# A change to a kernel

A Trainium2 kernel in Tile. Each change is traced through the code before it is run; then its result is given, and at the end why.

## The inputs

From the reference program:

~~~python
D_MODEL = 1024
BATCH = 1
SEQ = 1024
DEPTH = 2
N_MIXERS = 2
N_ATTN_LAYERS = (DEPTH + 1) // 2
N_HGRN_LAYERS = DEPTH // 2
ATTN_HEAD_DIM = 64
ATTN_HEADS = D_MODEL // ATTN_HEAD_DIM
DILATED_PATTERNS = ((128, 1), (512, 4), (2048, 16))
N_GROUPS = len(DILATED_PATTERNS)
ROPE_THETA = 10000.0
HGRN_EXPAND = 128
HGRN_HEADS = D_MODEL // HGRN_EXPAND
HGRN_DK = HGRN_EXPAND
HGRN_DV = D_MODEL // HGRN_HEADS
HGRN_CHUNK = 64
D_FF = 4 * D_MODEL
LN_EPS = 1e-5
RMS_EPS = 1e-6
DEEPNORM_ALPHA = (2 * DEPTH) ** 0.25
DEEPNORM_BETA = (8 * DEPTH) ** -0.25
kernel_name = 'hybrid_dilated_attn_hgrn2_deepnorm'
F32 = jnp.float32
_drawn_inputs = setup_inputs
def setup_inputs(seed: int = 0) -> dict:
    key = jax.random.key(seed)
    ks = jax.random.split(key, 13)
    d_attn_in = N_GROUPS * 3 * ATTN_HEADS * ATTN_HEAD_DIM
    d_attn_out = ATTN_HEADS * ATTN_HEAD_DIM
    d_hgrn_in = 2 * HGRN_HEADS * HGRN_DK + HGRN_HEADS * HGRN_DV
    d_hgrn_out = HGRN_HEADS * HGRN_DV
    nrm = lambda k, shape, scale: jax.random.normal(k, shape, F32) * scale
    return {
        'x': nrm(ks[0], (BATCH, SEQ, D_MODEL), 1.0),
        'attn_w_in': nrm(ks[1], (N_ATTN_LAYERS, D_MODEL, d_attn_in), D_MODEL ** -0.5),
        'attn_w_out': nrm(ks[2], (N_ATTN_LAYERS, d_attn_out, D_MODEL), d_attn_out ** -0.5 * DEEPNORM_BETA),
        'hgrn_w_in': nrm(ks[3], (N_HGRN_LAYERS, D_MODEL, d_hgrn_in), D_MODEL ** -0.5),
        'hgrn_w_out': nrm(ks[4], (N_HGRN_LAYERS, d_hgrn_out, D_MODEL), d_hgrn_out ** -0.5 * DEEPNORM_BETA),
        'hgrn_norm_g': 1.0 + nrm(ks[5], (N_HGRN_LAYERS, d_hgrn_out), 0.02),
        'lb_logits': nrm(ks[6], (DEPTH, HGRN_HEADS * HGRN_DK), 0.1),
        'ln_mix_g': 1.0 + nrm(ks[7], (DEPTH, D_MODEL), 0.02),
        'ln_mix_b': nrm(ks[8], (DEPTH, D_MODEL), 0.02),
        'ln_ffn_g': 1.0 + nrm(ks[9], (DEPTH, D_MODEL), 0.02),
        'ln_ffn_b': nrm(ks[10], (DEPTH, D_MODEL), 0.02),
        'ffn_w_up': nrm(ks[11], (DEPTH, D_MODEL, D_FF), D_MODEL ** -0.5),
        'ffn_w_down': nrm(ks[12], (DEPTH, D_FF, D_MODEL), D_FF ** -0.5 * DEEPNORM_BETA),
    }
def setup_inputs(seed=0):
    import zlib
    import numpy as np
    out = dict(_drawn_inputs(seed))
    spreads = {}
    factors = {'hgrn_norm_g': 60.239, 'lb_logits': 8.0}
    for name, (base, spread) in spreads.items():
        noise = np.random.default_rng([zlib.crc32(name.encode()), seed]).standard_normal(out[name].shape)
        drawn = base * np.exp(spread * noise) if base else spread * noise
        out[name] = __import__('jax').numpy.asarray(drawn.astype(out[name].dtype))
    for name, factor in factors.items():
        out[name] = (out[name] * factor).astype(out[name].dtype)
    return out
~~~

## The kernel

This version passes the check below.

~~~python
import math
from contextlib import ExitStack
import concourse.bass as bass
import concourse.tile as tile
from concourse import mybir
from concourse.masks import make_identity
from concourse._compat import with_exitstack
F32 = mybir.dt.float32
F32R = mybir.dt.float32r
U8 = mybir.dt.uint8
AF = mybir.ActivationFunctionType
ALU = mybir.AluOpType
AX = mybir.AxisListType
P = 128
D = 1024
S = 1024
NK = D // P
HD = 64
NPAIR = 8
DIL = (1, 4, 16)
NG = 3
FF = 4096
NFF = FF // P
ALPHA = 4 ** 0.25
LN_EPS = 1e-5
RMS_EPS = 1e-6
CH = 64
NCH = S // CH
NSLOT = 30
@with_exitstack
def trunk_kernel(
    ctx: ExitStack,
    tc: tile.TileContext,
    x: bass.AP,
    xT: bass.AP,
    w_attn: bass.AP,
    w_attn_out: bass.AP,
    w_hgrn: bass.AP,
    w_hgrn_out: bass.AP,
    hgrn_g: bass.AP,
    lb_logits: bass.AP,
    ln_mix_g: bass.AP,
    ln_mix_b: bass.AP,
    ln_ffn_g: bass.AP,
    ln_ffn_b: bass.AP,
    w_up: bass.AP,
    w_down: bass.AP,
    cos_t: bass.AP,
    sin_t: bass.AP,
    masks: bass.AP,
    cmask: bass.AP,
    smask: bass.AP,
    out: bass.AP,
):
    nc = tc.nc
    cp = ctx.enter_context(tc.tile_pool(name="cp", bufs=1))
    xp = ctx.enter_context(tc.tile_pool(name="xp", bufs=1))
    up = ctx.enter_context(tc.tile_pool(name="up", bufs=NSLOT))
    wp = ctx.enter_context(tc.tile_pool(name="wp", bufs=3))
    sp = ctx.enter_context(tc.tile_pool(name="sp", bufs=4))
    ps = ctx.enter_context(tc.tile_pool(name="ps", bufs=1, space=bass.MemoryType.PSUM))
    dp = ctx.enter_context(tc.tile_pool(name="dp", bufs=1, space=bass.MemoryType.DRAM))
    def U(name, dt=F32):
        return up.tile([P, 1024], dt, name=name, tag="u")
    def bank(tag, name):
        return ps.tile([P, 512], F32, name=name, tag=tag, bufs={"mm": 3, "s": 2, "pt": 2, "o": 1}[tag])
    def small(shape, name, bufs=4):
        return sp.tile(shape, F32, name=name, tag=name, bufs=bufs)
    act = nc.scalar.activation
    nc.scalar.preload_act_table_set("natural_log_exp_and_others")
    ident = cp.tile([P, P], F32, name="ident")
    make_identity(nc, ident)
    eps_ln = cp.tile([P, 1], F32, name="eps_ln")
    nc.gpsimd.memset(eps_ln, LN_EPS)
    eps_rms = cp.tile([P, 1], F32, name="eps_rms")
    nc.gpsimd.memset(eps_rms, RMS_EPS)
    one = cp.tile([P, 1], F32, name="one")
    nc.gpsimd.memset(one, 1.0)
    def split(raw, hi, lo):
        act(hi, raw, AF.Copy)
        nc.vector.tensor_sub(lo, raw, hi.bitcast(F32))
    def w_load(ap, name):
        raw = U(name + "r")
        nc.sync.dma_start(raw, ap)
        hi = U(name + "h", F32R)
        lo = U(name + "l", F32R)
        split(raw, hi, lo)
        return hi, lo
    def new_xT(half, name):
        return (xp.tile([P, NK, 512], F32R, name=f"{name}h{half}", tag=f"xh{half}"),
                xp.tile([P, NK, 512], F32R, name=f"{name}l{half}", tag=f"xl{half}"))
    def proj(w, xs):
        wh = w[0].rearrange("p (k c) -> p k c", c=P)
        wl = w[1].rearrange("p (k c) -> p k c", c=P)
        o = bank("mm", "pmm")
        for k in range(NK):
            nc.tensor.matmul(o, wh[:, k], xs[0][:, k], start=k == 0, stop=False)
            nc.tensor.matmul(o, wh[:, k], xs[1][:, k], start=False, stop=False)
            nc.tensor.matmul(o, wl[:, k], xs[0][:, k], start=False, stop=k == NK - 1)
        return o
    def rows(ps_t, a, w, t, dm, ks, start, stop):
        n = len(ks)
        for i, k in enumerate(ks):
            ah, al = a[k]
            wh, wl = w[k]
            c = slice(dm * 512, dm * 512 + 512)
            nc.tensor.matmul(ps_t, ah(t), wh[:, c], start=start and i == 0, stop=False)
            nc.tensor.matmul(ps_t, ah(t), wl[:, c], start=False, stop=False)
            nc.tensor.matmul(ps_t, al(t), wh[:, c], start=False, stop=stop and i == n - 1)
    def bcast_rows(ap, name):
        t = U(name)
        nc.sync.dma_start(t, ap.rearrange("(o d) -> o d", o=1).broadcast_to([P, D]))
        return t
    def ln_math(z, gB, bB):
        st = small([P, 2, 6], "lnst")
        for i in range(2):
            nc.vector.bn_stats(st[:, i], z[:, i * 512:(i + 1) * 512])
        mv = small([P, 2], "lnmv")
        nc.vector.bn_aggr(mv, st)
        w = small([P, 4], "lnw")
        act(w[:, 0:1], mv[:, 1:2], AF.Ln, bias=eps_ln)
        act(w[:, 1:2], w[:, 0:1], AF.Exp, scale=-0.5)
        r = w[:, 1:2]
        nc.vector.tensor_scalar(w[:, 2:3], mv[:, 1:2], LN_EPS, r, op0=ALU.add, op1=ALU.mult)
        nc.vector.tensor_scalar(w[:, 2:3], w[:, 2:3], r, -0.5, op0=ALU.mult, op1=ALU.mult)
        nc.vector.tensor_scalar(w[:, 3:4], w[:, 2:3], 1.5, r, op0=ALU.add, op1=ALU.mult)
        nb = small([P, 1], "lnnb")
        nc.vector.tensor_scalar(nb, mv[:, 0:1], w[:, 3:4], -1.0, op0=ALU.mult, op1=ALU.mult)
        act(z, z, AF.Identity, bias=nb, scale=w[:, 3:4])
        nc.vector.tensor_mul(z, z, gB)
        nc.gpsimd.tensor_add(z, z, bB)
    def ln_tr(t, z, xs):
        hi, lo = xs[t // 4]
        c = slice((t % 4) * P, (t % 4) * P + P)
        for j in range(2):
            pt = bank("pt", "lnpt")
            for i in range(4):
                k = j * 4 + i
                nc.tensor.transpose(pt[:, i * P:(i + 1) * P], z[:, k * P:(k + 1) * P], ident)
            pv = pt.rearrange("p (k c) -> p k c", c=P)
            act(hi[:, j * 4:j * 4 + 4, c], pv, AF.Copy)
            nc.vector.tensor_sub(lo[:, j * 4:j * 4 + 4, c], pv, hi[:, j * 4:j * 4 + 4, c].bitcast(F32))
    def attention():
        cosT = U("cosT")
        sinT = U("sinT")
        xs = []
        for h in range(2):
            xs.append(new_xT(h, "x"))
        w0 = []
        for h in range(2):
            for kk in range(4):
                raw = U("xraw")
                nc.sync.dma_start(raw, xT[h, :, kk * 1024:(kk + 1) * 1024])
                split(raw.rearrange("p (k c) -> p k c", c=512), xs[h][0][:, kk * 2:kk * 2 + 2],
                      xs[h][1][:, kk * 2:kk * 2 + 2])
                if h == 0 and kk == 0:
                    w0.append(w_load(w_attn[0], "w"))
        nc.sync.dma_start(cosT, cos_t)
        nc.sync.dma_start(sinT, sin_t)
        mask = cp.tile([P, 384], F32, name="mask")
        nc.sync.dma_start(mask, masks)
        ml = cp.tile([P, 2, NG, 256], F32, name="ml")
        nc.gpsimd.memset(ml, 1.0)
        fdram = dp.tile([2 * NPAIR, NG, S], F32, name="fdram")
        mdram = dp.tile([4, 2, NG * 4, S], F32, name="mdram")
        units = [(qd * 2 + pl, g) for qd in range(4) for pl in range(2) for g in range(NG)]
        blocks = []
        for (pr, g) in units:
            for t in range(3):
                blocks.append((g * 3 + t) * NPAIR + pr)
        loaded = {}
        def prefetch(i):
            if i < len(blocks) and i not in loaded:
                loaded[i] = w0[0] if i == 0 else w_load(w_attn[blocks[i]], "w")
        def cls(tl, g):
            d = DIL[g]
            return tl if d == 1 else tl.rearrange("p (r n) -> p n r", r=d)
        def nat(ap, g):
            d = DIL[g]
            return ap if d == 1 else ap.rearrange("p (n r) -> p n r", r=d)
        def rope(e, g, nm):
            rot = U("rot")
            for b4 in range(4):
                o = (b4 ^ 1) * 32
                nc.sync.dma_start(rot[b4 * 32:b4 * 32 + 32, :], e[o:o + 32, :])
            qT = U(nm)
            nc.vector.tensor_mul(cls(qT, g), nat(e, g), nat(cosT, g))
            nc.gpsimd.tensor_mul(rot, rot, sinT)
            nc.vector.tensor_add(cls(qT, g), cls(qT, g), nat(rot, g))
            return qT
        def pieces(pr, g, qT, kT, vT, og, sS):
            hc = g * 4 + (pr % 2) * 2
            st = {}
            def has_prev(b):
                return (g == 0 and b > 0) or (g == 1 and b % 2 == 1)
            def vtrans():
                vn = U("vn")
                for j in range(2):
                    pt = bank("pt", "vpt")
                    for i in range(4):
                        b = j * 4 + i
                        nc.tensor.transpose(pt[:, i * P:(i + 1) * P], vT[:, b * P:(b + 1) * P], ident)
                    nc.vector.tensor_copy(vn[:, j * 512:(j + 1) * 512], pt)
                st["vn"] = vn
            def qk(b0):
                sb = [bank("s", "s").rearrange("p (b k) -> p b k", b=2) for _ in range(2)]
                for j in range(2):
                    b = b0 + j
                    prev = has_prev(b)
                    n = 256 if prev else 128
                    k0 = (b - 1 if prev else b) * P
                    for h in range(2):
                        nc.tensor.matmul(sb[h][:, j, :n], qT[h * HD:(h + 1) * HD, b * P:(b + 1) * P],
                                         kT[h * HD:(h + 1) * HD, k0:k0 + n], start=True, stop=True,
                                         skip_group_check=True)
                for j in range(2):
                    b = b0 + j
                    prev = has_prev(b)
                    n = 256 if prev else 128
                    m = mask[:, 0:256] if prev else (mask[:, 256:384] if g == 2 else mask[:, 128:256])
                    p = wp.tile([P, 2, 256], F32, name="p", tag="p")
                    for h in range(2):
                        nm = sS[:, 0, hc + h, b:b + 1]
                        nc.vector.tensor_tensor_reduce(p[:, h, :n], sb[h][:, j, :n], m, -0.125, 3.0e38,
                                                       op0=ALU.add, op1=ALU.min, accum_out=nm)
                    for h in range(2):
                        act(p[:, h, :n], p[:, h, :n], AF.Exp, bias=sS[:, 0, hc + h, b:b + 1], scale=-1.0,
                            accum_out=sS[:, 1, hc + h, b:b + 1])
                    st["p", b] = p
            def ptr(b):
                p = st.pop(("p", b))
                nb = 2 if has_prev(b) else 1
                pt = bank("pt", "ppt")
                for h in range(2):
                    for i in range(nb):
                        nc.tensor.transpose(pt[:, (h * nb + i) * P:(h * nb + i + 1) * P],
                                            p[:, h, i * P:(i + 1) * P], ident)
                pts = wp.tile([P, 512], F32, name="pts", tag="pts")
                if b % 2:
                    nc.vector.tensor_copy(pts[:, :2 * nb * P], pt[:, :2 * nb * P])
                else:
                    act(pts[:, :2 * nb * P], pt[:, :2 * nb * P], AF.Copy)
                st["pt", b] = pts
            def pv(b):
                if b % 4 == 0:
                    st["o"] = bank("o", "o")
                o = st["o"]
                pts = st.pop(("pt", b))
                nb = 2 if has_prev(b) else 1
                for i in range(nb):
                    kb = b - nb + 1 + i
                    for h in range(2):
                        nc.tensor.matmul(o[h * HD:(h + 1) * HD, (b % 4) * P:(b % 4 + 1) * P],
                                         st["vn"][:, kb * P + h * HD:kb * P + (h + 1) * HD],
                                         pts[:, (h * nb + i) * P:(h * nb + i + 1) * P],
                                         start=i == 0, stop=i == nb - 1, skip_group_check=True)
                if b % 4 == 3:
                    hb = b // 4
                    d = DIL[g]
                    if d == 1:
                        act(og[:, hb * 512:(hb + 1) * 512], o, AF.Copy)
                    else:
                        r = d // 2
                        act(og.rearrange("p (n r) -> p r n", r=d)[:, hb * r:(hb + 1) * r, :],
                            o.rearrange("p (r n) -> p r n", r=r), AF.Copy)
            return [
                [vtrans, lambda: qk(0)],
                [lambda: ptr(0), lambda: ptr(1), lambda: qk(2)],
                [lambda: pv(0), lambda: pv(1), lambda: ptr(2), lambda: ptr(3), lambda: qk(4)],
                [lambda: pv(2), lambda: pv(3), lambda: ptr(4), lambda: ptr(5), lambda: qk(6)],
                [lambda: pv(4), lambda: pv(5), lambda: ptr(6), lambda: ptr(7)],
                [lambda: pv(6), lambda: pv(7)],
            ]
        def combine_tr(qd, sS):
            pt = bank("pt", "mpt")
            for w in range(2):
                nc.tensor.transpose(pt[:96, w * P:(w + 1) * P], sS[:, w].rearrange("p a b -> p (a b)"), ident)
            sr = wp.tile([96, 256], F32, name="sr", tag="p")
            nc.vector.tensor_copy(sr, pt[:96, 0:256])
            for w in range(2):
                nc.sync.dma_start(mdram[qd, w].rearrange("a (b q) -> (a b) q", q=P), sr[:, w * P:(w + 1) * P])
            for g in range(NG):
                d = DIL[g]
                n = 256 // d
                for w in range(2):
                    for i in range(4):
                        dst = ml[32 * i:32 * i + 4, w, g, :]
                        src = mdram[qd, w, g * 4:g * 4 + 4, :]
                        if d == 1:
                            nc.sync.dma_start(dst, src[:, i * 256:(i + 1) * 256])
                        else:
                            nc.sync.dma_start(dst.rearrange("p (r n) -> p r n", r=d),
                                              src.rearrange("p (r n) -> p r n", r=d)[:, :, i * n:(i + 1) * n])
        def combine(qd, ogs, oN):
            def cv(tl, g):
                d = DIL[g]
                return tl if d == 1 else tl.rearrange("p (r n) -> p n r", r=d)
            m = ml[:, 0]
            l = ml[:, 1]
            v = nc.vector
            mn = wp.tile([P, 256], F32, name="mn", tag="p")
            v.tensor_tensor(nat(mn, 1), nat(m[:, 0], 1), cv(m[:, 1], 1), op=ALU.min)
            v.tensor_tensor(nat(mn, 2), nat(mn, 2), cv(m[:, 2], 2), op=ALU.min)
            for g in range(NG):
                v.tensor_sub(cv(m[:, g], g), nat(mn, g), cv(m[:, g], g))
            act(m, m, AF.Exp)
            v.tensor_mul(l, l, m)
            den = wp.tile([P, 256], F32, name="den", tag="p")
            v.tensor_add(nat(den, 1), nat(l[:, 0], 1), cv(l[:, 1], 1))
            v.tensor_add(nat(den, 2), nat(den, 2), cv(l[:, 2], 2))
            v.reciprocal(den, den)
            for g in range(NG):
                v.tensor_mul(nat(l[:, g], g), cv(m[:, g], g), nat(den, g))
            for q in range(4):
                nc.sync.dma_start(fdram[qd * 4:qd * 4 + 4, :, q * 256:(q + 1) * 256], l[32 * q:32 * q + 4])
            for pl in range(2):
                h0 = qd * 4 + pl * 2
                acc = ogs[pl][0]
                for g in range(NG):
                    fb = U("fb")
                    for h in range(2):
                        nc.sync.dma_start(fb[h * HD:(h + 1) * HD, :],
                                          fdram[h0 + h, g:g + 1, :].broadcast_to([HD, S]))
                    eng = nc.gpsimd if g == 1 else nc.vector
                    eng.tensor_mul(ogs[pl][g], ogs[pl][g], fb)
                nc.vector.tensor_add(acc, acc, ogs[pl][2])
                nc.vector.tensor_add(acc, acc, ogs[pl][1])
                oN.append(acc)
        oN = []
        fill = None
        tail = None
        prefetch(0)
        ui = 0
        for qd in range(4):
            sS = small([P, 2, NG * 4, 8], "stats", 2)
            ogs = [[None] * NG for _ in range(2)]
            for pl in range(2):
                pr = qd * 2 + pl
                for g in range(NG):
                    es = []
                    res = []
                    for t in range(3):
                        bi = ui * 3 + t
                        prefetch(bi + 1)
                        w = loaded[bi]
                        e = U("e" if t < 2 else "vT")
                        for h in range(2):
                            o = proj(w, xs[h])
                            if t < 2:
                                act(e[:, h * 512:(h + 1) * 512], o, AF.Copy)
                            else:
                                d = DIL[g]
                                if d == 1:
                                    act(e[:, h * 512:(h + 1) * 512], o, AF.Copy)
                                else:
                                    n = 512 // d
                                    act(e.rearrange("p (r n) -> p n r", r=d)[:, h * n:(h + 1) * n, :],
                                        o.rearrange("p (n r) -> p n r", r=d), AF.Copy)
                            if fill is not None:
                                for f in fill[t * 2 + h]:
                                    f()
                        res.append(rope(e, g, "qT" if t == 0 else "kT") if t < 2 else e)
                        del loaded[bi]
                    if tail is not None:
                        for f in tail:
                            f()
                        tail = None
                    ogs[pl][g] = U("og")
                    fill = pieces(pr, g, *res, ogs[pl][g], sS)
                    ui += 1
            tail = [lambda qd=qd, sS=sS: combine_tr(qd, sS), lambda qd=qd, ogs=ogs: combine(qd, ogs, oN)]
        return oN, fill, tail
    def outproj_ln(w_dram, oN, fill, tail, resid, gB_ap, bB_ap, name):
        a = {}
        w = {}
        xo = [new_xT(h, name + "o") for h in range(2)]
        def split_k(k, h):
            split(oN[k][:, h * 512:(h + 1) * 512], xo[h][0][:, k], xo[h][1][:, k])
        for k in range(NK):
            a[k] = (lambda t, k=k: xo[t // 4][0][:, k, (t % 4) * P:(t % 4) * P + P],
                    lambda t, k=k: xo[t // 4][1][:, k, (t % 4) * P:(t % 4) * P + P])
        for h in range(2):
            for k in range(6):
                if h == 0:
                    w[k] = w_load(w_dram[k], "wo")
                split_k(k, h)
        z = []
        step = 0
        NA = 6
        for t in range(8):
            zt = U("z")
            nc.sync.dma_start(zt, resid(t))
            z.append(zt)
        for t in range(NA):
            for dm in range(2):
                o = bank("mm", "pmm")
                rows(o, a, w, t, dm, range(6), True, True)
                c = slice(dm * 512, dm * 512 + 512)
                nc.vector.scalar_tensor_tensor(z[t][:, c], z[t][:, c], ALPHA, o, op0=ALU.mult, op1=ALU.add)
                if step < len(fill):
                    for f in fill[step]:
                        f()
                step += 1
                if step == len(fill):
                    for f in tail:
                        f()
                    for k in (6, 7):
                        w[k] = w_load(w_dram[k], "wo")
        for h in range(2):
            for k in (6, 7):
                split_k(k, h)
        gB = bcast_rows(gB_ap, "gB")
        bB = bcast_rows(bB_ap, "bB")
        xn = [None, None]
        def tr(t):
            if xn[t // 4] is None:
                xn[t // 4] = new_xT(t // 4, name + "n")
            ln_tr(t, z[t], xn)
        lag = {5: (0, 1), 6: (2, 3), 7: (4, 5)}
        for t in range(8):
            for dm in range(2):
                o = bank("mm", "pmm")
                c = slice(dm * 512, dm * 512 + 512)
                if t < NA:
                    rows(o, a, w, t, dm, (6, 7), True, True)
                    nc.vector.tensor_add(z[t][:, c], o, z[t][:, c])
                else:
                    rows(o, a, w, t, dm, range(8), True, True)
                    nc.vector.scalar_tensor_tensor(z[t][:, c], z[t][:, c], ALPHA, o, op0=ALU.mult, op1=ALU.add)
            ln_math(z[t], gB, bB)
            for u in lag.get(t, ()):
                tr(u)
        xn[1] = xn[1] or new_xT(1, name + "n")
        return z, xn, [lambda: tr(6), lambda: tr(7)]
    def ffn(li, z, xs, late, gB_ap, bB_ap, last):
        wu, wd, hs = {}, {}, {}
        def pre_up(f):
            if f < NFF and f not in wu:
                wu[f] = w_load(w_up[li, f], "wu")
        def pre_down(f):
            if f < NFF and f not in wd:
                wd[f] = w_load(w_down[li, f], "wd")
        def up_evac(f, h, o):
            if h == 0:
                hs[f] = (U("hh", F32R), U("hl", F32R))
            hh, hl = hs[f]
            c = slice(h * 512, (h + 1) * 512)
            r = wp.tile([P, 512], F32, name="r", tag="p")
            act(r, o, AF.Relu)
            nc.gpsimd.tensor_mul(r, r, r)
            act(hh[:, c], r, AF.Copy)
            nc.vector.tensor_sub(hl[:, c], r, hh[:, c].bitcast(F32))
        def up_pair(f0, by_half):
            order = [(f, h) for h in range(2) for f in (f0, f0 + 1)] if by_half else \
                    [(f, h) for f in (f0, f0 + 1) for h in range(2)]
            for f, h in order:
                pre_up(f)
                pre_up(f + 1)
                up_evac(f, h, proj(wu[f], xs[h]))
                if late:
                    late.pop(0)()
            for f in (f0, f0 + 1):
                del wu[f]
        cnt = [0]
        def down(fs, first, done=None):
            a = {}
            for f in fs:
                hh, hl = hs.pop(f)
                a[f] = (lambda t, hh=hh: hh[:, t * P:(t + 1) * P], lambda t, hl=hl: hl[:, t * P:(t + 1) * P])
            w = {f: wd.pop(f) for f in fs}
            for t in range(8):
                for dm in range(2):
                    o = bank("s" if cnt[0] % 2 else "pt", "pdn")
                    cnt[0] += 1
                    rows(o, a, w, t, dm, fs, True, True)
                    c = slice(dm * 512, dm * 512 + 512)
                    if first:
                        nc.vector.scalar_tensor_tensor(z[t][:, c], z[t][:, c], ALPHA, o, op0=ALU.mult, op1=ALU.add)
                    else:
                        nc.vector.tensor_add(z[t][:, c], o, z[t][:, c])
                if done is not None:
                    done(t)
        gB = bB = None
        xn = [None, None]
        def tr(t):
            if xn[t // 4] is None:
                xn[t // 4] = new_xT(t // 4, f"f{li}n")
            ln_tr(t, z[t], xn)
        def done(t):
            ln_math(z[t], gB, bB)
            if last:
                nc.sync.dma_start(out[t * P:(t + 1) * P, :], z[t])
            else:
                nc.sync.dma_start(x3d[t * P:(t + 1) * P, :], z[t])
                if t >= 2:
                    tr(t - 2)
        up_pair(0, True)
        ng = NFF // 2
        for i in range(ng - 2):
            pre_down(2 * i)
            pre_down(2 * i + 1)
            up_pair(2 * i + 2, False)
            down([2 * i, 2 * i + 1], i == 0)
        for f in range(NFF - 4, NFF):
            pre_down(f)
        gB = bcast_rows(gB_ap, "gB")
        bB = bcast_rows(bB_ap, "bB")
        up_pair(NFF - 2, False)
        down(list(range(NFF - 4, NFF)), False, done)
        return xn, [lambda: tr(6), lambda: tr(7)]
    def hgrn_consts():
        lg = cp.tile([P, 2, 8], F32, name="lg")
        nc.sync.dma_start(lg, lb_logits)
        cc = {}
        def c8(name):
            cc[name] = cp.tile([P, 8], F32, name="hc_" + name)
            return cc[name]
        v = nc.vector
        mx = c8("mx")
        v.tensor_tensor(mx, lg[:, 0], lg[:, 1], op=ALU.max)
        e = cp.tile([P, 2, 8], F32, name="hc_e")
        for i in range(2):
            v.tensor_sub(e[:, i], lg[:, i], mx)
        act(e, e, AF.Exp)
        den = c8("den")
        v.tensor_add(den, e[:, 0], e[:, 1])
        v.reciprocal(den, den)
        for i in range(2):
            v.tensor_mul(e[:, i], e[:, i], den)
        lb = c8("lb")
        v.tensor_add(lb, e[:, 0], e[:, 1])
        v.tensor_sub(lb, lb, e[:, 0])
        oml = c8("oml")
        v.tensor_scalar(oml, lb, -1.0, 1.0, op0=ALU.mult, op1=ALU.add)
        def safe_ln(src, name):
            t = c8(name)
            v.tensor_scalar(t, src, 1e-18, None, op0=ALU.max)
            act(t, t, AF.Ln)
            return t
        def cut(t, src, name):
            m = c8(name)
            v.tensor_scalar(m, src, 0.0, None, op0=ALU.is_gt)
            v.tensor_mul(t, t, m)
            v.tensor_scalar(m, m, -1.0, 1e30, op0=ALU.add, op1=ALU.mult)
            v.tensor_add(t, t, m)
        A = safe_ln(lb, "A")
        cut(A, lb, "Am")
        C = safe_ln(oml, "C")
        dd = c8("dd")
        v.tensor_scalar(dd, oml, -1.0, 1.0, op0=ALU.mult, op1=ALU.add)
        iz = c8("iz")
        v.tensor_scalar(iz, dd, 0.0, None, op0=ALU.is_equal)
        v.tensor_scalar(dd, dd, 1e-30, None, op0=ALU.max)
        v.reciprocal(dd, dd)
        v.tensor_mul(dd, dd, lb)
        v.tensor_mul(C, C, dd)
        v.tensor_mul(iz, iz, lb)
        v.tensor_sub(C, C, iz)
        cut(C, oml, "Cm")
        CA = c8("CA")
        v.tensor_sub(CA, C, A)
        g = cp.tile([P, 8], F32, name="hg")
        nc.sync.dma_start(g, hgrn_g)
        cm = cp.tile([P, 512], U8, name="cm")
        cmf = wp.tile([P, 512], F32, name="cmf", tag="p")
        nc.sync.dma_start(cmf, cmask)
        v.tensor_copy(cm, cmf)
        return A, C, CA, g, cm
    def hgrn(xs, late, consts):
        A, C, CA, gT, cm = consts
        aTt = U("aT")
        nc.gpsimd.memset(aTt, 0.0)
        aTs = [aTt[:, 0:512], aTt[:, 512:1024]]
        sm = U("smask")
        nc.sync.dma_start(sm, smask)
        order = [(hd, t) for hd in range(8) for t in (1, 0, 2)]
        loaded = {}
        def prefetch(i):
            if i < len(order) and i not in loaded:
                hd, t = order[i]
                loaded[i] = w_load(w_hgrn[t * 8 + hd], "w")
        def head_pieces(hd, kd, kd2, qd, vT, dec, oNt):
            st = {}
            def trans(src, name):
                d = U(name)
                for j in range(2):
                    pt = bank("pt", "hpt")
                    for i in range(4):
                        b = j * 4 + i
                        nc.tensor.transpose(pt[:, i * P:(i + 1) * P], src[:, b * P:(b + 1) * P], ident)
                    act(d[:, j * 512:(j + 1) * 512], pt, AF.Copy)
                st[name] = d
            def amat(j):
                s = bank("s", "as")
                for i in range(4):
                    t = j * 4 + i
                    nc.tensor.matmul(s[:, i * P:(i + 1) * P], kd[:, t * P:(t + 1) * P], qd[:, t * P:(t + 1) * P],
                                     start=True, stop=True, skip_group_check=True)
                nc.vector.copy_predicated(aTs[j], cm, s)
            def kv(j):
                if j == 0:
                    st["S"] = [U("stA"), U("stB")]
                kb = [bank("s", "kvps") for _ in range(2)]
                cs = [c for c in range(j * 8, j * 8 + 8) if c < NCH - 1]
                for c in cs:
                    r = slice((c % 2) * CH, (c % 2) * CH + CH)
                    t = c // 2
                    nc.tensor.matmul(kb[c % 2][:, (t % 4) * P:(t % 4 + 1) * P], st["k2n"][r, t * P:(t + 1) * P],
                                     st["vn"][r, t * P:(t + 1) * P], start=True, stop=True, skip_group_check=True)
                for c in cs:
                    dst = state(c + 1)
                    kvc = kb[c % 2][:, (c // 2 % 4) * P:(c // 2 % 4 + 1) * P]
                    if c == 0:
                        nc.vector.tensor_copy(dst, kvc)
                    else:
                        nc.vector.scalar_tensor_tensor(dst, state(c), dec[:, c:c + 1], kvc,
                                                       op0=ALU.mult, op1=ALU.add)
            def state(c):
                return st["S"][c // 8][:, (c % 8) * P:(c % 8 + 1) * P]
            def omat(j):
                o = bank("o", "ho")
                for i in range(4):
                    t = j * 4 + i
                    cs = slice(i * P, (i + 1) * P)
                    nc.tensor.matmul(o[:, cs], aTs[j][:, cs], st["vn"][:, t * P:(t + 1) * P],
                                     start=True, stop=False, skip_group_check=True)
                    for c in (2 * t, 2 * t + 1):
                        if c == 0:
                            continue
                        nc.tensor.matmul(o[(c % 2) * CH:(c % 2) * CH + CH, cs], qd[:, c * CH:(c + 1) * CH],
                                         state(c), start=False, stop=c % 2 == 1, skip_group_check=True)
                sq = wp.tile([P, 512], F32, name="sq", tag="p")
                act(sq, o, AF.Square)
                w = small([P, 4, 4], "rms")
                nc.vector.tensor_reduce(w[:, 0], sq.rearrange("p (t e) -> p t e", e=P), axis=AX.X, op=ALU.add)
                nc.vector.tensor_scalar(w[:, 0], w[:, 0], 1.0 / P, RMS_EPS, op0=ALU.mult, op1=ALU.add)
                act(w[:, 1], w[:, 0], AF.Ln)
                act(w[:, 1], w[:, 1], AF.Exp, scale=-0.5)
                nc.vector.tensor_mul(w[:, 2], w[:, 0], w[:, 1])
                nc.vector.tensor_mul(w[:, 2], w[:, 2], w[:, 1])
                nc.vector.tensor_scalar(w[:, 2], w[:, 2], -0.5, 1.5, op0=ALU.mult, op1=ALU.add)
                nc.vector.tensor_mul(w[:, 3], w[:, 2], w[:, 1])
                on = wp.tile([P, 512], F32, name="on", tag="pts")
                nc.vector.tensor_mul(on.rearrange("p (t e) -> p t e", e=P), o.rearrange("p (t e) -> p t e", e=P),
                                     w[:, 3].unsqueeze(2).broadcast_to([P, 4, P]))
                st["on", j] = on
            def otr(j):
                on = st.pop(("on", j))
                pt = bank("pt", "opt")
                for i in range(4):
                    nc.tensor.transpose(pt[:, i * P:(i + 1) * P], on[:, i * P:(i + 1) * P], ident)
                act(oNt[:, j * 512:(j + 1) * 512], pt, AF.Identity, scale=gT[:, hd:hd + 1])
            return [
                [lambda: trans(vT, "vn"), lambda: trans(kd2, "k2n")],
                [lambda: amat(0), lambda: amat(1)],
                [lambda: kv(0)],
                [lambda: kv(1), lambda: omat(0)],
                [lambda: omat(1)],
                [lambda: otr(0)],
                [lambda: otr(1)],
            ]
        oN = []
        pend = []
        prefetch(0)
        n = 0
        for hd in range(8):
            e = {}
            slots = [(t, h) for t in (1, 0, 2) for h in range(2)]
            if hd == 0:
                slots = [(t, h) for h in range(2) for t in (1, 0, 2)]
                for i in range(3):
                    prefetch(i)
            seen = set()
            cur = {}
            for t, h in slots:
                bi = hd * 3 + (1, 0, 2).index(t)
                prefetch(bi)
                prefetch(bi + 1)
                if t not in e:
                    e[t] = U(("qe", "ze", "vTh")[t])
                o = proj(loaded[bi], xs[h])
                act(e[t][:, h * 512:(h + 1) * 512], o, AF.Copy)
                if pend:
                    for f in pend.pop(0):
                        f()
                if late:
                    late.pop(0)()
                if h == 1 and t == 1:
                    z = e[1]
                    a1 = U("a1")
                    act(a1, z, AF.Abs)
                    act(a1, a1, AF.Exp, scale=-1.0)
                    act(a1, a1, AF.Ln, bias=one)
                    ls = U("ls")
                    nc.vector.scalar_tensor_tensor(ls, z, 0.0, a1, op0=ALU.min, op1=ALU.subtract)
                    nc.vector.scalar_tensor_tensor(z, z, 0.0, a1, op0=ALU.max, op1=ALU.add)
                    act(a1, ls, AF.Abs, bias=CA[:, hd:hd + 1])
                    act(a1, a1, AF.Exp, scale=-1.0)
                    act(a1, a1, AF.Ln, bias=one)
                    nc.vector.tensor_scalar(ls, ls, C[:, hd:hd + 1], A[:, hd:hd + 1], op0=ALU.add, op1=ALU.max)
                    nc.vector.tensor_add(ls, ls, a1)
                    nc.vector.tensor_tensor_scan(a1, sm, ls, 0.0, op0=ALU.mult, op1=ALU.add)
                    b = a1
                    bl = b.rearrange("p (c i) -> p c i", i=CH)[:, :, CH - 1:CH]
                    nc.gpsimd.tensor_add(z, z, b)
                    act(ls, z, AF.Exp, bias=C[:, hd:hd + 1], scale=-1.0)
                    zv = z.rearrange("p (c i) -> p c i", i=CH)
                    nc.vector.tensor_tensor(zv, bl.broadcast_to([P, NCH, CH]), zv, op=ALU.subtract)
                    act(z, z, AF.Exp, bias=C[:, hd:hd + 1])
                    dec = small([P, NCH], "dec", 2)
                    act(dec, bl.rearrange("p c i -> p (c i)"), AF.Exp)
                    cur.update(kd=ls, kd2=z, dec=dec, b=b)
                if h == 1 and t == 0:
                    q = e[0]
                    a3 = U("a3")
                    act(a3, q, AF.Abs)
                    act(a3, a3, AF.Exp, scale=-1.0)
                    act(a3, a3, AF.Ln, bias=one)
                    nc.vector.scalar_tensor_tensor(a3, q, 0.0, a3, op0=ALU.min, op1=ALU.subtract)
                    nc.gpsimd.tensor_add(a3, a3, cur["b"])
                    act(a3, a3, AF.Exp)
                    nc.vector.tensor_mul(q, q, a3)
                    cur["qd"] = q
            for i in range(3):
                del loaded[hd * 3 + i]
            oNt = U("oN")
            oN.append(oNt)
            new = head_pieces(hd, cur["kd"], cur["kd2"], cur["qd"], e[2], cur["dec"], oNt)
            pend = [(pend[i] if i < len(pend) else []) + new[i] for i in range(len(new))]
        return oN, pend, []
    x3d = dp.tile([S, D], F32, name="x3d")
    oN, fill, tail = attention()
    z, xs, late = outproj_ln(w_attn_out, oN, fill, tail, lambda t: x[t * P:(t + 1) * P, :],
                             ln_mix_g[0], ln_mix_b[0], "a")
    hc = hgrn_consts()
    xs, late = ffn(0, z, xs, late, ln_ffn_g[0], ln_ffn_b[0], False)
    oN, fill, tail = hgrn(xs, late, hc)
    z, xs, late = outproj_ln(w_hgrn_out, oN, fill, tail, lambda t: x3d[t * P:(t + 1) * P, :],
                             ln_mix_g[1], ln_mix_b[1], "h")
    ffn(1, z, xs, late, ln_ffn_g[1], ln_ffn_b[1], True)
def _constants():
    import numpy as np
    f = np.float32
    half = HD // 2
    inv = (f(10000.0) ** (-np.arange(half, dtype=f) * f(2.0 / HD))).astype(f)
    ang = inv[:, None] * np.arange(S, dtype=f)[None, :]
    c, s = np.cos(ang).astype(f), np.sin(ang).astype(f)
    cos_t = np.concatenate([c, c, c, c], 0)
    sin_t = np.concatenate([-s, s, -s, s], 0)
    qi = np.arange(P)[:, None]
    kj = np.arange(P)[None, :]
    neg = f(-1.0e30)
    prev = np.where(kj >= qi, f(0), neg)
    own = np.where(kj <= qi, f(0), neg)
    pk = np.where((kj <= qi) & (kj // 64 == qi // 64), f(0), neg)
    masks = np.concatenate([prev, own, pk], 1).astype(f)
    cm = ((kj >= qi) & (kj // CH == qi // CH)).astype(f)
    cmask = np.tile(cm, (1, 4))
    sm = np.ones((P, S), f)
    sm[:, ::CH] = 0.0
    return {"cos_t": cos_t, "sin_t": sin_t, "masks": masks, "cmask": cmask, "smask": sm}
def _arrays(inputs):
    import numpy as np
    i = {k: np.asarray(v) for k, v in inputs.items()}
    def cols(w):
        n = w.shape[-1] // P
        return w.reshape(NK, P, n, P).transpose(2, 1, 0, 3).reshape(n, P, NK * P)
    x = i["x"][0]
    xt = x.T.reshape(NK, P, 2, 512).transpose(2, 1, 0, 3).reshape(2, P, NK * 512)
    arr = {
        "x": x,
        "xT": xt,
        "w_attn": cols(i["attn_w_in"][0]),
        "w_attn_out": i["attn_w_out"][0].reshape(NK, P, D),
        "w_hgrn": cols(i["hgrn_w_in"][0]),
        "w_hgrn_out": i["hgrn_w_out"][0].reshape(NK, P, D),
        "hgrn_g": i["hgrn_norm_g"][0].reshape(8, P).T,
        "lb_logits": i["lb_logits"].reshape(2, 8, P).transpose(2, 0, 1),
        "ln_mix_g": i["ln_mix_g"],
        "ln_mix_b": i["ln_mix_b"],
        "ln_ffn_g": i["ln_ffn_g"],
        "ln_ffn_b": i["ln_ffn_b"],
        "w_up": np.stack([cols(i["ffn_w_up"][l]) for l in range(2)]),
        "w_down": i["ffn_w_down"].reshape(2, NFF, P, D),
    }
    arr.update(_constants())
    return {k: np.ascontiguousarray(v) for k, v in arr.items()}
def kernel(**inputs):
    import numpy as np
    import concourse.bacc as _bacc
    import concourse.tile as _tile
    from concourse import mybir as _mybir
    from concourse.bass_utils import run_bass_kernel_spmd as _run
    nc = _bacc.Bacc("TRN2", target_bir_lowering=False, num_devices=1)
    arrays = {f"in_{k}_dram": v for k, v in _arrays(inputs).items()}
    args = [nc.dram_tensor(k, v.shape, _mybir.dt.from_np(v.dtype), kind="ExternalInput").ap()
            for k, v in arrays.items()]
    o = nc.dram_tensor("out_0_dram", (S, D), F32, kind="ExternalOutput").ap()
    with _tile.TileContext(nc) as tc:
        trunk_kernel(tc, *args, o)
    r = _run(nc, [arrays], core_ids=[0])
    return r.results[0]["out_0_dram"].reshape(1, S, D)
~~~

## The check

Each version is built for the chip and then run in the instruction-level simulator with its race detector on. The run must end, and the outputs must be finite and agree with the reference within bounds. A version can fail by a data race, a semaphore race, a deadlock, NaN or inf, wrong values, a read of memory that it has not written, or a refusal by the build. The simulator fills memory that was never written with NaN and refuses most reads of bytes that still belong to an earlier tile. Tile gives a tile its slot at its first write; tiles of one tag take their slots in the order in which the code first writes them, while other ready work may be reordered; a deadlock over slots is found when the kernel is built.

## Change 1, to the kernel above

~~~diff
--- before.py
+++ after.py
@@ -313,7 +313,8 @@
                 v.tensor_mul(nat(l[:, g], g), cv(m[:, g], g), nat(den, g))
             for q in range(4):
                 nc.sync.dma_start(fdram[qd * 4:qd * 4 + 4, :, q * 256:(q + 1) * 256], l[32 * q:32 * q + 4])
-            for pl in range(2):
+        def combine_mul(qd, pl, ogs, oN):
+            if True:
                 h0 = qd * 4 + pl * 2
                 acc = ogs[pl][0]
                 for g in range(NG):
@@ -328,7 +329,7 @@
                 oN.append(acc)
         oN = []
         fill = None
-        tail = None
+        tail = {}
         prefetch(0)
         ui = 0
         for qd in range(4):
@@ -361,14 +362,15 @@
                                     f()
                         res.append(rope(e, g, "qT" if t == 0 else "kT") if t < 2 else e)
                         del loaded[bi]
-                    if tail is not None:
-                        for f in tail:
-                            f()
-                        tail = None
                     ogs[pl][g] = U("og")
                     fill = pieces(pr, g, *res, ogs[pl][g], sS)
+                    for i, f in tail.items():
+                        fill[i].append(f)
+                    tail = {}
                     ui += 1
-            tail = [lambda qd=qd, sS=sS: combine_tr(qd, sS), lambda qd=qd, ogs=ogs: combine(qd, ogs, oN)]
+            tail = {0: lambda qd=qd, sS=sS: combine_tr(qd, sS), 2: lambda qd=qd, ogs=ogs: combine(qd, ogs, oN),
+                    4: lambda qd=qd, ogs=ogs: combine_mul(qd, 0, ogs, oN),
+                    5: lambda qd=qd, ogs=ogs: combine_mul(qd, 1, ogs, oN)}
         return oN, fill, tail
     def outproj_ln(w_dram, oN, fill, tail, resid, gB_ap, bB_ap, name):
         a = {}
@@ -387,11 +389,14 @@
         z = []
         step = 0
         NA = 6
-        for t in range(8):
-            zt = U("z")
-            nc.sync.dma_start(zt, resid(t))
-            z.append(zt)
+        def load_z(t):
+            while len(z) <= min(t, 7):
+                zt = U("z")
+                nc.sync.dma_start(zt, resid(len(z)))
+                z.append(zt)
+        load_z(1)
         for t in range(NA):
+            load_z(t + 2)
             for dm in range(2):
                 o = bank("mm", "pmm")
                 rows(o, a, w, t, dm, range(6), True, True)
@@ -400,12 +405,11 @@
                 if step < len(fill):
                     for f in fill[step]:
                         f()
+                elif step - len(fill) in tail:
+                    tail[step - len(fill)]()
                 step += 1
-                if step == len(fill):
-                    for f in tail:
-                        f()
-                    for k in (6, 7):
-                        w[k] = w_load(w_dram[k], "wo")
+        for k in (6, 7):
+            w[k] = w_load(w_dram[k], "wo")
         for h in range(2):
             for k in (6, 7):
                 split_k(k, h)
@@ -618,7 +622,7 @@
             def state(c):
                 return st["S"][c // 8][:, (c % 8) * P:(c % 8 + 1) * P]
             def omat(j):
-                o = bank("o", "ho")
+                o = bank("o" if j == 0 else "s", "ho")
                 for i in range(4):
                     t = j * 4 + i
                     cs = slice(i * P, (i + 1) * P)
@@ -654,8 +658,8 @@
                 [lambda: trans(vT, "vn"), lambda: trans(kd2, "k2n")],
                 [lambda: amat(0), lambda: amat(1)],
                 [lambda: kv(0)],
-                [lambda: kv(1), lambda: omat(0)],
-                [lambda: omat(1)],
+                [lambda: kv(1)],
+                [lambda: omat(0), lambda: omat(1)],
                 [lambda: otr(0)],
                 [lambda: otr(1)],
             ]
@@ -727,7 +731,7 @@
             oN.append(oNt)
             new = head_pieces(hd, cur["kd"], cur["kd2"], cur["qd"], e[2], cur["dec"], oNt)
             pend = [(pend[i] if i < len(pend) else []) + new[i] for i in range(len(new))]
-        return oN, pend, []
+        return oN, pend, {}
     x3d = dp.tile([S, D], F32, name="x3d")
     oN, fill, tail = attention()
     z, xs, late = outproj_ln(w_attn_out, oN, fill, tail, lambda t: x[t * P:(t + 1) * P, :],
~~~

### Trace

1. The hunks, in order.
- Hunk 1: the multiply loop of `combine` becomes `combine_mul(qd, pl, ogs, oN)`; touches `fb` (tag `u`), `fdram`, `ogs`, and the moment of `oN.append(acc)`.
- Hunk 2: `tail` becomes a dict.
- Hunk 3: the tail of quad qd is appended to `fill` entries 0, 2, 4, 5 of the first unit of qd+1; touches `sS` (`stats`, 2 slots), `ml`, `mdram`, tags `p`, `pt`, `u`.
- Hunk 4: `z` tiles are loaded two ahead by `load_z`; tag `u`.
- Hunk 5: tail entries run at steps after `fill`; `w[6]`, `w[7]` are loaded after the loop.
- Hunk 6: `omat(1)` takes a bank of tag `s`.
- Hunk 7: `omat(0)` moves to entry 4, beside `omat(1)`.
- Hunk 8: `hgrn` returns `{}`.

2. When does the tail run? Number the units ui = 6·qd + 3·pl + g. The `fill` made at the end of unit u runs during u+1. Tail qd is set after ui 6qd+5, is appended to the fill made at the end of 6qd+6, and runs in 6qd+7. Its inputs come from the fill of 6qd+5, which runs in 6qd+6, so every `sS` statistic and `og` half is traced before its read. For qd=0, 1, 2 the tails run in ui 7, 13, 19. After ui 23 the dict for qd=3 is returned and nothing clears it.

3. Is `oN` complete in `outproj_ln`? On entry it holds 6 tiles, and the first loop splits `range(6)`. For attention `len(fill)` is 6 and the steps are 0..11. Steps 6, 8, 10, 11 give keys 0, 2, 4, 5, so `combine_mul(3,0)` and `(3,1)` append `oN[6]` and `oN[7]` before `split_k(6, h)`. For hgrn `len(fill)` is 7; steps 7..11 find an empty dict, and `oN` has all 8 tiles. `w[6]`, `w[7]` are first read in the second loop, after their loads.

4. Is every `z` loaded before use? `load_z(1)` gives z0, z1. At t=0 comes z2, at t=3 z5, at t=5 `load_z(7)` gives z7. All eight exist for the second loop. The source `resid(len(z))` is evaluated before the append, so the index matches the tile.

5. `stats`, `ml`, DRAM. Quad qd+1's `sS` is first written by `qk(0)` in entry 0 in ui 6qd+7, just before `combine_tr(qd)`; two are live in 2 slots. Quad qd+2's first write is in 6qd+13, long after. `combine` reads `ml` in entry 2, after its writes in entry 0. `fdram` is written in entry 2 and read in entries 4 and 5. These are tiles of a pool, so Tile tracks the order.

6. Does tag `p` (3 slots) overflow? Entry 0: `qk(0)` leaves p0, p1 live until `ptr` in entry 1; `sr` takes the third slot and frees after its DMAs. Entry 2: `ptr(2)`, `ptr(3)` free p2, p3; `qk(4)` writes p4, p5, held until entry 3. Then `combine` writes `mn` into the third slot, and `den` needs a fourth. The last reader of `mn` is `v.tensor_sub(cv(m[:, g], g), nat(mn, g), ...)`, which precedes the first write of `den` and does not depend on it. So `den` inherits the slot of `mn`, and three slots are enough. In entry 0, `sr` holds its `pt` bank only until its `tensor_copy`.

7. Does tag `u` (30 slots) overflow in attention? The worst case is ui 19, where tail 2 runs. Held throughout: `cosT`, `sinT` (2); `oN` of qd 0 and 1 (4); six `og` of qd 2 (6): 12. The fill of ui 18 holds qT, kT, vT, `vn`, `og`.
- t=0: vT frees after `vtrans`. Weights are current hi, lo plus next raw, hi, lo (5). With `e`, `rot`, new qT (3) and qT, kT, `vn`, `og` (4): 24, or 25 with vT.
- t=1: 12 + 4 + new qT + `e`, `rot`, kT + 5 = 25; old qT and kT free after `qk(6)`.
- t=2: 12 + `vn`, `og` + qT, kT, vT + 5 = 22, plus three `fb` = 25.
`og` takes its slot only at its first write in `pv(3)`, so these are upper bounds. The margin is 5.

8. Tag `u` in the attention `outproj_ln`. The first loop adds six hi/lo pairs (12) while `oN[0..5]` free one by one after their h=1 split. Held for the fill and tail: five written `og` of qd 3, and qT, kT, vT: 8. `cosT` and `sinT` have been read for the last time. The peak at k=5, h=0 is 6 + 12 + 1 raw + 8 = 27. Afterwards: 12 + 8 = 20. At t=0: z0..z2, `vn`: 24. At t=1: z3, sixth `og`, vT gone, 25; qT, kT free at step 3. At t=5: 12 + 8 z + 6 `og` = 26, plus three `fb` = 29, and each `fb` frees after its multiply. After the combines two `og` remain: 22, plus `w[6]`, `w[7]` with raws at most 28; with raws freed and `gB`, `bB` it is 28. The count never passes 30. For hgrn the first loop holds `oN[0..6]`, 12 weights, a raw, `aT`, kd, kd2, qd, vT: 25; later loads stay no higher than before the change.

9. `omat(1)` on tag `s` (2 slots). `kv(1)` in entry 3 writes both `kb` banks; their readers are the Vector state updates in `kv(1)`, which need nothing later. `omat(1)` then gets a freed slot, and holds it until `nc.vector.tensor_mul(on...)`. With merged `pend` (7 entries, 6 slots per head), entry 0 carries the previous head's `otr(1)`, and the next use of `s` is `amat` in entry 1. No cycle forms. Tag `pts`: `on` 0 and 1, 2 of 3, with `on` 1 read before the next `omat`.

10. Written-bits in the new bank. Per the Trainium skill, PSUM — Partial Sum Buffer, a first matmul clears the bits of the whole bank on the quadrants it writes. Each i opens with `start=True` over 128 partitions, setting the bits on `cs`; the 64-partition matmuls with `start=False` add there before the next i clears. Finished columns keep their data. All 512 columns are written before `act(sq, o, AF.Square)`, so nothing from `kb` is read. The bank shape `[P, 512]` is unchanged, and all matmuls use 128 rows. `omat(1)` needs state(8..15): state(8) from `kv(0)`, 9..15 from `kv(1)`, both earlier. `aTs` is rewritten only in the next head's entry 1.

11. Weighing. No index, missing write or accumulation fault turned up, and the arithmetic is unchanged. The remaining exposure is slots. The riskiest new access is the first write of `den` beside p4 and p5, closed by the `v.tensor_sub` on `mn` that precedes it; next is the count of 29 of 30 in step 8. The forecast is a pass.

Verdict before the run: it passes the check (chance of passing: 80 in 100).

### Result

The version passed the check.

## Why change 1 passed

A near version deadlocked:

~~~text
DeadlockException: Deadlock detected!
Tile wol_8925 (needed by I-8927, InstTensorTensor from kernel.py::81) is waiting for a slot of tag 'u' of pool 'up' (bufs=30); all of that tag's slots are held by og_6753, og_7192, og_7541, og_7874, og_8235, og_8578, woh_8585, woh_8593, woh_8601, woh_8609, woh_8617, woh_8625, woh_8918, woh_8924, wol_8586, wol_8594, wol_8602, wol_8610, wol_8618, wol_8626, wol_8919, wor_8922, z_8643, z_8645, z_8647, z_8649, z_8651, z_8653, z_8655, z_8657.
If the tiles on a line above must be live at the same time, raise bufs= for their tag or give some of them another tag.
  line 801, in kernel: with _tile.TileContext(nc) as tc:
~~~

From that version to this one:

~~~diff
--- before.py
+++ after.py
@@ -390,9 +390,12 @@
         step = 0
         NA = 6
-        for t in range(8):
-            zt = U("z")
-            nc.sync.dma_start(zt, resid(t))
-            z.append(zt)
+        def load_z(t):
+            while len(z) <= min(t, 7):
+                zt = U("z")
+                nc.sync.dma_start(zt, resid(len(z)))
+                z.append(zt)
+        load_z(1)
         for t in range(NA):
+            load_z(t + 2)
             for dm in range(2):
                 o = bank("mm", "pmm")
@@ -406,7 +409,6 @@
                     tail[step - len(fill)]()
                 step += 1
-                if step == len(fill):
-                    for k in (6, 7):
-                        w[k] = w_load(w_dram[k], "wo")
+        for k in (6, 7):
+            w[k] = w_load(w_dram[k], "wo")
         for h in range(2):
             for k in (6, 7):
~~~

The deciding place is tag `u` (`NSLOT = 30`) in the attention `outproj_ln`. The change moves the last quad's multiplies to steps 10 and 11, so the six `og` tiles stay live to the end of the `NA` loop. There they sit beside 12 weight tiles and 8 `z`, which makes 26. That leaves four slots for `fb`, and each `fb` frees after its `tensor_mul`.

The lines that keep it right are `for k in (6, 7): w[k] = w_load(w_dram[k], "wo")`, now placed after the loop. Both `combine_mul` calls have run by then, two `og` remain, and the count is at most 22 + 6 = 28.

The near version loaded `w[6]`, `w[7]` at `step == len(fill)`, before the tail. Its message lists 6 `og`, 8 `woh`, 7 `wol`, `wor_8922` and 8 `z`, which is 30, with `wol_8925` waiting. Tile first writes tiles of one tag in code order (the check's rule). So every `fb` comes after `wol_8925`, no `og` can free, and the raw is held by the waiting subtraction itself. The unchanged kernel also loads inside the loop, but runs `tail` first. All eight `z` are live by t=5 with or without `load_z`; restoring only one of the two edits was not run.

On a chip. No chip run of this version is shown, and a pass in the simulator leaves that open.

The trace in hindsight. Step 8 decided it: 26 tiles plus three `fb` is 29 of 30, and the `w[6]`, `w[7]` loads come after the combines, at most 28. The near version's 30 holders are those 26 tiles plus four from the loads of `w[6]` and `w[7]`. Step 10's "all matmuls use 128 rows" is true of `omat`, which is what the new bank needed; it does not hold for the whole kernel, since `kv` slices `r` to `CH` = 64 rows and `qk` slices to `HD` = 64 rows. The result settles the two risks of step 11: the build found slots for `den` and for tag `u`. No step rested on left-out lines.

To carry over. When the step that frees tiles of a shared tag is deferred, count that tag's live tiles at each first write that now precedes it in code order. Include the tiles the freeing step itself needs, here `fb`.
